# A change to a kernel

A Trainium2 kernel in raw Bass. Each change is traced through the code before it is run; then its result is given, and at the end why.

## The inputs

From the reference program:

~~~python
D_MODEL = 1024
BATCH = 1
SEQ = 512
DEPTH = 1
DEC_BATCH = 8
DEC_SEQ = 1
PAST_LEN = 1024
PAGE_SIZE = 128
MIX_WIDTH = D_MODEL
MLA_WIDTH = D_MODEL // 2
POOL_WIDTH = MIX_WIDTH - MLA_WIDTH
MLA_HEADS = 4
V_HEAD = MLA_WIDTH // MLA_HEADS
QK_NOPE = 128
QK_ROPE = 64
Q_LORA = 384
KV_LORA = 256
MLA_SCALE = (QK_NOPE + QK_ROPE) ** -0.5
Q_BLOCK = 128
POOL_WINDOWS = (2, 4, 8, 16)
POOL_GROUPS = len(POOL_WINDOWS)
POOL_GROUP_W = POOL_WIDTH // POOL_GROUPS
POOL_STATE = max(POOL_WINDOWS) - 1
N_MEM = 256
MEM_HEADS = 4
MEM_HEAD_DIM = D_MODEL // MEM_HEADS
MEM_SCALE = MEM_HEAD_DIM ** -0.5
D_FF = -(-8 * D_MODEL // (3 * 256)) * 256
IN_WIDTH = Q_LORA + KV_LORA + QK_ROPE + POOL_WIDTH
ROPE_THETA = 10000.0
EPS = 1e-6
kernel_name = "hymba_mla_pool_memxattn_step"
~~~

The reference program's inputs, by name, type and shape:

~~~text
x_prompt: float32 [1, 512, 1024]
x_sample: float32 [8, 1, 1024]
mem_prompt: float32 [1, 256, 1024]
cache_kv_latent: float32 [1, 80, 128, 256]
cache_k_rope: float32 [1, 80, 128, 64]
cache_pool: float32 [1, 8, 15, 512]
cache_mem_k: float32 [1, 8, 256, 4, 256]
cache_mem_v: float32 [1, 8, 256, 4, 256]
page_table: int32 [8, 8]
norm_mix: float32 [1, 1024]
w_in: float32 [1, 1024, 1216]
q_norm: float32 [1, 384]
w_uq: float32 [1, 384, 768]
kv_norm: float32 [1, 256]
w_uk: float32 [1, 256, 4, 128]
w_uv: float32 [1, 256, 4, 128]
w_pool: float32 [1, 4, 128, 128]
pool_scale: float32 [1, 512]
w_out: float32 [1, 1024, 1024]
norm_x: float32 [1, 1024]
mem_norm: float32 [1, 1024]
w_xq: float32 [1, 1024, 1024]
w_mk: float32 [1, 1024, 1024]
w_mv: float32 [1, 1024, 1024]
w_xo: float32 [1, 1024, 1024]
norm_ffn: float32 [1, 1024]
w_gate: float32 [1, 1024, 2816]
w_up: float32 [1, 1024, 2816]
w_down: float32 [1, 2816, 1024]
norm_final: float32 [1024]
~~~

## The kernel

This version passes the check below. Parts that the changes do not touch are left out, as marked.

~~~python
from contextlib import ExitStack
import numpy as np
import concourse.bass as bass
from concourse import mybir
F32 = mybir.dt.float32
F32R = mybir.dt.float32r
I32 = mybir.dt.int32
U32 = mybir.dt.uint32
ALU = mybir.AluOpType
ACT = mybir.ActivationFunctionType
AX = mybir.AxisListType.X
P = 128
# ... lines 13 to 15 left out
NB = 8
# ... lines 17 to 20 left out
NH = 4
# ... lines 22 to 29 left out
MD = 256
# ... lines 31 to 36 left out
MEM_SCALE = float(MD) ** -0.5
# ... lines 38 to 57 left out
MEM_TILES = ([("mm", j) for j in range(4)] + [("mv", 0, i) for i in (0, 1)] + [("mm", 4), ("mm", 5)] +
             [("mv", 1, i) for i in (0, 1)] + [("mm", 6), ("mm", 7)] + [("mv", h, i) for h in (2, 3) for i in (0, 1)])
# ... lines 60 to 70 left out
H_EARLY = 6
def weight_pieces():
    o = []
    for j in range(J0, NF):
        o += [("B11", j)] + [("B22", j - 1)] * (j > J0) + [("T2", j), ("T1", j), ("T3", j), ("B21", j), ("T4", j)]
    return o + [("B22", NF - 1)]
# ... lines 77 to 83 stand in the diff
ADDED = {1: 0, 2: 1, 3: 2, 6: 3}
class Order:
    def __init__(self, keys):
        self.at = {k: n for n, k in enumerate(keys)}
        assert len(self.at) == len(keys)
    def __getitem__(self, key):
# ... lines 90 to 92 left out
def bank_order():
# ... lines 94 to 136 left out
    def mem_scores(h):
        return [("cs", h, 0), ("cs", h, 1)]
    def mixed(h):
        return [("cpv", h, 0), ("cpv", h, 1)]
    def turned(h):
        return [("cpt", h, 0), ("cpt", h, 1)]
    for m in range(KD):
        o += [("xq", m, f) for f in (0, 1)]
        if m == 0:
            o += [("ssq", "nxs")]
        if m in (2, 4, 6):
            o += [("qt", m // 2 - 1)]
# ... lines 149 to 157 stand in the diff
        o += [("g", j, 0), ("g", j, 1)]
        if j == 0:
            o += [("ssq", "nf")]
        o += [("u", j, 0)]
        if j == 0:
            o += [("bf",)]
# ... lines 164 to 173 left out
def val_order():
    o = [("gT",), ("xsg",), ("xs1",)] + [("x1", c) for c in range(0, KD, 2)]
    o += [("ms", "n1"), ("n1d",), ("bc",)]
# ... lines 177 to 180 left out
    o += [("ms", "nkv"), ("nkd",)]
# ... lines 182 to 184 left out
    o += [("ms", "nq"), ("rq",)]
# ... lines 186 to 189 left out
    for n in range(len(us)):
        o += [("rs",) + v for v in us[n + 1:n + 2]] + [("negm",) + v for v in us[n + 3:n + 4]]
        if n == len(us) - 1:
            o += [("turned", 0)]
    for b in range(1, NB):
        if b in ADDED:
            o += [("xo1", ADDED[b], 0)]
        o += [("turned", b)]
    o += [("bias",), ("own_p",), ("spread_p",), ("xo1", 4, 0), ("rows",), ("xo1", 5, 0)]
    for n, m in enumerate(OUT_ORDER):
        o += [("xo1", m, f) for f in (0, 1) if f or m >= NFIRST]
        if n == MT_AT - 3:
# ... lines 202 to 209 stand in the diff
        if m == 4:
            o += [("T2", J0), ("T4", J0)]
        o += [("xo2", m, f) for f in (0, 1)]
    o += [("ms", "nf"), ("nfd",)]
    for j in range(J0):
        if j == 1:
# ... lines 216 to 236 left out
    for g in (0, 1):
        o += [("xo3", KD - 1, g), ("ms", "nz", g), ("z", g)] + [("zs",)] * g + [("yinv", g)]
        o += [("yout", t) for t in Y_GROUP[g] if t % 2 == 0]
    return o
def split_order():
# ... lines 242 to 260 left out
    o += [("mm", j) for j in range(4)] + [("mv", 0), ("mm", 4), ("mm", 5)] + pair("cpt", 0) + [("mv", 1)] + pair("cpv", 0)
    o += [("mm", 6), ("mm", 7)] + pair("cpt", 1) + [("mv", 2)] + pair("cpv", 1) + pair("cpt", 2) + [("mv", 3)]
# ... lines 263 to 270 left out
ROOTS = ["n1", "nkv", "nq", "mem", "nxs", "nx", "nf", "nz0", "nz1"]
# ... lines 272 to 274 left out
BY_LOW = ("ot", "py", "pt", "uvs", "mt", "xq", "mv", "cpt", "cpv", "cot")
BY_VALUE = {
    "ssq": lambda norm, *f: ("ms", norm) + f,
# ... lines 278 to 283 left out
def build(nc, a, consts, outs):
# ... lines 285 to 288 left out
    with ctx:
# ... lines 290 to 305 left out
        ident = keep("ident", [P])
# ... lines 307 to 312 left out
        ones = keep("ones", [P])
# ... lines 314 to 333 left out
        cols = keep("cols", [8, NB, NH])
        xsg = cols[:, 0:2].rearrange("p a b h -> p (a b h)").rearrange("p (c n) -> p c n", c=KD)
        n1_all = cols[:, 7].rearrange("p b h -> p (b h)")[:, 0:8]
        n1 = n1_all[:, 0:5]
        diag = keep("diag", [NB * NH])
# ... lines 339 to 454 left out
        rx = at("rx", [5], F32, o_tmp + 3584)
        x_scale = at("x_scale", [2, 4], F32, o_tmp + 3616)
        Sc = keep("Sc", [NB, 2, NH])
        Dc = keep("Dc", [NB, 2, NH])
        Pcs = keep("Pcs", [NB, 2, NH])
# ... lines 460 to 545 left out
        v_used = sem("v_used")
# ... lines 547 to 549 left out
        s_exp, c_exp = sem("s_exp"), sem("c_exp")
# ... lines 551 to 596 left out
        def freed(eng, key):
            if key[0] == "xt":
                copied(eng, key[1])
            elif key[0] in BY_LOW:
                eng.wait_ge(lo, SPLIT[key] + 1)
            elif key[0] in BY_REST:
                eng.wait_ge(rest_lo, REST[key] + 1)
            elif key[0] in BY_VALUE:
                eng.wait_ge(val, VAL[BY_VALUE[key[0]](*key[1:])] + 1)
            elif key[0] == "sc":
                eng.wait_ge(part_set, key[1] + 1)
            elif key[0] == "sx":
# ... lines 609 to 641 left out
        for key in MEM_TILES:
            if key[0] == "mm":
# ... lines 644 to 659 left out
        def used(eng, s):
# ... lines 661 to 666 left out
            elif s >= S_FFN:
                j, i = divmod(s - S_FFN, 2)
                full(eng, ("gu"[i], j, 1))
            elif s >= S_XO:
                full(eng, ("xo", s - S_XO, 1))
            elif s >= S_MEM:
                key = MEM_TILES[s - S_MEM]
                if key[0] == "mv" and key[2] == 0:
# ... lines 675 to 677 left out
            elif s >= S_XQ:
                full(eng, ("xq", s - S_XQ, 1))
            elif s >= S_OUT:
                full(eng, ("o", OUT_ORDER[s - S_OUT], 1))
            elif S_OUT0 <= s < S_UVS:
                full(eng, ("o", s - S_OUT0, 0))
            elif s >= S_UK:
# ... lines 685 to 696 left out
        def pair_free(eng, q):
            if q >= NPAIR:
                eng.wait_ge(product, q - NPAIR + 1)
            elif PAIR_AT[q] < 6:
# ... lines 701 to 703 left out
        def home_free(eng, s):
# ... lines 705 to 707 left out
            elif s >= SPL:
# ... lines 709 to 724 left out
        def spent(eng, g, i):
            eng.wait_ge(q_spent, 2 * g + i + 1)
# ... lines 727 to 737 left out
        def _(sp):
            def load_w(s):
                if S_DOWN <= s < S_DOWN + 2:
                    sp.wait_ge(piece_lo, PIECE["B22", NF - 2] + 1)
                elif s >= RAW:
                    sp.wait_ge(w_lo, 2 * (s - RAW + 1))
                k, n, parts = slots[s]
                view = wraw[:, s % RAW, 0:k * n].rearrange("p (k n) -> p k n", k=k)
                for c0, width, src in parts:
                    sp.dma_start(view[:, :, c0:c0 + width], src).then_inc(w_loaded[s % RAW], 16)
            sp.dma_start(ident[:, :], consts[:, 0:P]).then_inc(ident_in, 16)
            sp.dma_start(x_nat[0:NB, 4, :], a["x_sample"].rearrange("b t d -> (b t) d")).then_inc(xs_in, 16)
            for i in (0, 1):
                half = slice(i * 512, (i + 1) * 512)
                sp.dma_start(x_nat[:, 0:4, half], a["x_prompt"][0].rearrange("(t p) d -> p t d", p=P)[:, :, half]).then_inc(x_in[i], 16)
                load_w(i)
            c = P
            for t, n in ((perm, P), (mask, P)):
                sp.dma_start(t[:, :], consts[:, c:c + n]).then_inc(consts_in, 16)
                c += n
            sp.dma_start(wuk_raw[:, :, :], a["w_uk"][0].rearrange("(k p) h n -> p k (h n)", p=P)).then_inc(wuk_in, 16)
            sp.dma_start(cp_nat[0:NB * NST, :], a["cache_pool"][0].rearrange("b t c -> (b t) c")).then_inc(cp_in, 16)
            load_w(2)
            load_w(3)
            sp.dma_start(rope_c[:, :], consts[:, c:c + T]).then_inc(rope_in, 16)
            sp.dma_start(rope_s[:, :], consts[:, c + T:c + 2 * T]).then_inc(rope_in, 16)
            sp.dma_start(small[:, :], consts[:, c + 2 * T:]).then_inc(rope_in, 16)
            for i in range(NPG):
                rows = slice(i * P // NPG, (i + 1) * P // NPG)
                sp.dma_start(page_ids[rows, :], a["page_table"][:, i:i + 1].rearrange("b o -> o b")
                             .to_broadcast([P // NPG, NB]), allow_slow_non_contiguous=True).then_inc(ids_in, 16)
            sp.dma_start(o_pools[0, :, 0:NST - 1, :], a["cache_pool"][0, :, 1:NST, :]).then_inc(stored, 16)
            for s in range(4, S_OUT + 3):
                load_w(s)
            sp.wait_ge(lo, SPLIT["uvs",] + 1)
            def load_kv(n):
                src = a["cache_mem_k" if n < NB else "cache_mem_v"][0, n % NB]
                dst = kv_slot[(K_SLOT + V_SLOT)[n]]
                sp.dma_start(dst[:, :, :], src.rearrange("(p m) h d -> p m (h d)", m=2)).then_inc((k_in + v_in)[n], 16)
            for s in range(S_OUT + 3, S_XQ + 2):
                load_w(s)
                if s < S_OUT + 5:
                    t = s - S_OUT - 3
                    sp.dma_start(m_nat[:, t, :], a["mem_prompt"][0, t * P:(t + 1) * P, :]).then_inc(mem_in, 16)
                elif s < S_OUT + 8:
                    load_kv(s - S_OUT - 5)
            full(sp, ("o", KD - 1, 1))
            for b in range(3, 7):
                load_kv(b)
                load_w(S_XQ + b - 1)
            for s in range(S_XQ + 6, S_MEM + 2):
                load_w(s)
            for i in range(2, len(MEM_TILES) + 2):
                load_w(S_MEM + i)
                if i == 3:
# ... lines 793 to 809 stand in the diff
                elif j > J0 + 1:
                    sp.wait_ge(piece_lo, PIECE["B22", j - 2] + 1)
                for name, k0, k1, c in (("w_gate", 0, 4, WB), ("w_up", 0, 8, 2 * WB), ("w_gate", 4, 8, 0)):
                    dst = braw[(j - J0) % 2][:, c:c + (k1 - k0) * P].rearrange("p (k n) -> p k n", n=P)
                    sp.dma_start(dst, columns(a[name][0], j * P, k0, k1)).then_inc(b_loaded[(j - J0) % 2], 16)
            for s in range(S_XO + 2, NSLOT):
                if s == S_XO + 3:
                    full(sp, ("xo", 0, 0))
# ... lines 818 to 822 left out
                if s == S_DOWN + 6:
                    multiplied(sp, "B22", NF - 1)
                    sp.dma_start(g_row[:, :], a["norm_final"].rearrange("(o d) -> o d", o=1).to_broadcast([P, D])).then_inc(g_row_in, 16)
            for t in range(0, 5, 2):
                sp.wait_ge(val, VAL["yout", t] + 1)
                store_y(sp, t)
            sp.wait_ge(stored, 16 * 7)
            for i in (0, 1):
                sp.wait_ge(kv_st[i], 16 * NH)
            sp.wait_ge(y_st, 80)
        @block.gpsimd
        def _(gp):
# ... lines 835 to 839 left out
            gp.memset(ones[:, :], 1.0).then_inc(ones_set, 1)
            gp.wait_ge(ones_set, 1)
            def squares(norm, src, chunks, at_, acc=acc, sq=sq, between=None):
                prev = {"nkv": None, "nq": "nkv", "nx": "nq", "nf": "nx"}[norm]
# ... lines 844 to 908 left out
            def gather(b):
# ... lines 910 to 913 left out
                elif b == 2:
                    gp.wait_ge(lo, SPLIT["qr", 1, 1] + 1)
                elif b == 3:
                    full(gp, ("in", 9, 1))
                elif b == 4:
                    gp.wait_ge(pv_done, NH)
                elif b >= 5:
                    gp.wait_ge(val, VAL["turned", b - 4] + 1)
# ... lines 922 to 925 left out
            for n, (h, i) in enumerate(units()):
# ... lines 927 to 929 left out
                elif i < 2:
                    own_value = VAL["qr", 1, 1] + 1
                    gp.wait_ge(val, own_value)
                elif i == 2:
# ... lines 934 to 936 left out
                gp.tensor_scalar(inv_diag[i][:, :], ident[:, :], stat[:, 3, i:i + 1], 0.0, ALU.mult, ALU.add).then_inc(inv_placed, 1)
# ... lines 938 to 945 left out
            for t in (0, 1):
                gp.tensor_scalar(m_diag[:, t, :], ident[:, :], mem_ss[:, 2 + t:3 + t], 0.0, ALU.mult, ALU.add).then_inc(mem_placed, 1)
# ... lines 948 to 956 left out
                    rows = q_rows[h0:h0 + 1, b0_:b1_ + 1, :] if h0 == h1 else q_rows[h0:h1 + 1, b0_:b0_ + 1, :]
                    gp.dma_start(q_by[n % QBUF][:, 0:len(members), :], rows.rearrange("h b d -> (h b) d").unsqueeze(0)
                                 .to_broadcast([P, len(members), MD])).then_inc(q_in[n % QBUF], 16)
            def first_rows():
                broadcast_rows(0)
# ... lines 962 to 968 stand in the diff
            squares("nf", "xo2", range(KD), lambda c: xT[:, c, :])
        @block.scalar
        def _(act):
            splits = [0]
            def split_w(s):
# ... lines 974 to 979 left out
            def high(key, dst, src, scale=1.0):
                assert SPLIT[key] == splits[0], key
                splits[0] += 1
                act.activation(dst, src, ACT.Copy, scale=scale).then_inc(hi, 1)
            def after(key):
                act.wait_ge(val, VAL[key] + 1)
            def stage(key, dst, src):
                frees(act.activation(dst, src, ACT.Copy), key)
            def query_rows(h):
                after(("rx",))
                if h >= 2:
                    act.wait_ge(q_out[h - 2], 16)
                frees(act.activation(q_nat[0:NB, h % 2, :], full(act, ("qt", h))[0:NB, 0:MD], ACT.Copy, scale=rx[0:NB, 4:5]),
# ... lines 993 to 995 left out
            def roots(norm, t):
                after(("ms", norm))
# ... lines 998 to 1032 left out
            after(("ms", "n1"))
            act.activation(n1, n1, ACT.Sqrt).then_inc(root, 1)
            def turned_weights():
# ... lines 1036 to 1038 left out
                act.activation(copies[:, :, :, :], ident[:, :].rearrange("p (k x) -> p k x", x=SQ).unsqueeze(2)
                               .to_broadcast([P, P // SQ, P // SQ, SQ]), ACT.Copy).then_inc(copies_made, 1)
                act.activation(ident_r[:, :], ident[:, :], ACT.Copy).then_inc(mask_made, 1)
                act.activation(mask_r[:, :], mask[:, :], ACT.Copy, scale=1e-8).then_inc(mask_made, 1)
                act.activation(minus_r[:, :], ident[:, :], ACT.Copy, scale=-1.0).then_inc(mask_made, 1)
# ... lines 1044 to 1172 left out
            def exps(n):
# ... lines 1174 to 1176 left out
                frees(act.activation(prob[i][:, :], b[:, 0:(i + 1) * P], ACT.Exp, bias=stat[:, 1, i:i + 1],
                                     scale=q_scale[:, i:i + 1], accum_out=stat[:, 2, i:i + 1]), ("s", h, i))
# ... lines 1179 to 1193 left out
            for n, (h, i) in enumerate(us):
                b = full(act, ("pt", h, i))
                turned = b[:, 0:(i + 1) * P].rearrange("p (j q) -> p j q", j=i + 1)
                *most, (j0, j1, rows) = pt_parts(i)
                for k0, k1, r in most:
                    act.activation(PT_hi[h % 2][:, r, :], turned[:, k0:k1, :], ACT.Copy)
                high(("pt", h, i), PT_hi[h % 2][:, rows, :], turned[:, j0:j1, :])
# ... lines 1201 to 1220 left out
            act.activation(S[:, :, :].rearrange("p j t -> p (j t)"), accS, ACT.Exp, bias=srow[:, 5:6], scale=MLA_SCALE,
                           accum_out=srow[:, 6:7]).then_inc(s_exp, 1)
            act.activation(srow[0:SQ, 8:9], srow[0:SQ, 7:8], ACT.Exp, bias=srow[0:SQ, 5:6], scale=MLA_SCALE).then_inc(s_exp, 1)
# ... lines 1224 to 1227 left out
            for n, m in enumerate(OUT_ORDER):
# ... lines 1229 to 1238 left out
                if n == MT_AT:
                    for k in range(4):
                        b = full(act, ("mt", k))
                        act.activation(mT_hi[:, 2 * k, :], b[:, 0:NMEM], ACT.Copy, scale=gain(G_MEM + 2 * k))
                        high(("mt", k), mT_hi[:, 2 * k + 1, :], b[:, NMEM:2 * NMEM], gain(G_MEM + 2 * k + 1))
            for m in range(KD):
                split_w(S_XQ + m + 2)
                if m == 0:
                    roots("nxs", rx[:, 4:5])
# ... lines 1248 to 1251 left out
                if m == 6:
                    roots("nx", rx[:, 0:4])
# ... lines 1254 to 1262 left out
            def split_next(key):
                split_w(S_MEM + MEM_TILES.index(key) + 2)
            def key_tile(j):
                split_next(("mm", j))
                if j >= 4:
                    act.wait_ge(lo, SPLIT["mm", j - 4] + 1)
                    freed(act, ("mn", j // 2 - 2))
                stage(("mm", j), kv_T[:, j % 4, :], full(act, ("mm", j))[:, 0:NMEM])
                freed(act, ("mm", j))
                if j >= 4:
                    for ip in (0, 1):
                        full(act, ("cs", j // 2 - 2, ip))
                high(("mm", j), mk_hi[:, j // 2 % 2, j % 2, :], kv_T[:, j % 4, :])
            def key_rows(h):
                dst = staged()
                stage(("mn", h), dst, full(act, ("mn", h)).rearrange("p (t c) -> p t c", t=2))
                freed(act, ("mn", h))
                store(o_mk, h)
            def value_tile(h):
                if h:
                    split_next(("mv", h, 0))
                    split_next(("mv", h, 1))
                dst = staged()
# ... lines 1286 to 1292 stand in the diff
                act.wait_ge(v_staged, h + 1)
                store(o_mv, h)
            def cexps(h):
                after(("cnegm", h))
                if h >= 2:
                    full(act, ("cpt", h - 2, 1))
                for ip in (0, 1):
                    b = full(act, ("cs", h, ip))
                    for i in (0, 1):
                        c = 2 * ip + i
                        ins = act.activation(Pc[:, h % 2, ip, i, :], b[:, i * NMEM:(i + 1) * NMEM], ACT.Exp,
                                             bias=cstat[:, 1, h % 2, c:c + 1], scale=x_scale[:, 0, c:c + 1],
                                             accum_out=cstat[:, 2, h % 2, c:c + 1])
                    frees(ins, ("cs", h, ip))
            def turned(h):
                for mb in (0, 1):
                    b = full(act, ("cpt", h, mb))
# ... lines 1310 to 1316 stand in the diff
                    spent(act, 8, 1)
                else:
                    act.wait_ge(v_used, 4)
                for dc in (0, 1):
                    high(("cpv", h, dc), A_hi[:, 2 * h + dc, 0:TP], full(act, ("cpv", h, dc)))
            key_tile(0)
            query_rows(3)
            for j in (1, 2, 3):
                key_tile(j)
            split_next(("mv", 0, 0))
            split_next(("mv", 0, 1))
            cexps(0)
            key_rows(0)
# ... lines 1330 to 1337 stand in the diff
            value_tile(1)
# ... lines 1339 to 1344 stand in the diff
            cexps(3)
            key_rows(3)
            value_tile(2)
            mixed(1)
            turned(2)
            value_tile(3)
            mixed(2)
            turned(3)
            act.wait_ge(v_used, NB)
            act.activation(co_nat[:, :], accO[:, 0:MD], ACT.Copy).then_inc(co_set, 1)
            high(("cot",), by_chunk(A_hi), by_row(full(act, ("cot",))))
            mixed(3)
# ... lines 1357 to 1366 left out
            for m in range(KD):
                split_w(S_XO + m + 2)
                if m == 3:
                    act.activation(srow[0:1, 15:16], ones[0:1, 0:1], ACT.Sqrt).then_inc(root_ready, 1)
# ... lines 1371 to 1476 left out
            for m in range(KD):
# ... lines 1478 to 1480 left out
                if m == 4:
                    act.activation(y_first[0:1, :], ones[0:1, 0:1], ACT.Sqrt).then_inc(root_ready, 1)
# ... lines 1483 to 1487 left out
            for g, ts in enumerate(Y_GROUP):
                for i, t in enumerate(ts):
                    row_squares(t, 2, full(act, ("z", g))[:, i * P:(i + 1) * P])
                after(("ms", "nz", g))
# ... lines 1492 to 1495 left out
                act.activation(x_rows[:, t, :], x_rows[:, t, :], ACT.Copy, scale=y_rstd[:, t:t + 1]).then_inc(y_act, 1)
# ... lines 1497 to 1500 left out
        def _(dve):
# ... lines 1502 to 1546 left out
            dve.tensor_reduce(fold[:, :], ident[:, :].rearrange("p (g x) -> p x g", x=SQ), AX, ALU.add).then_inc(fold_set, 1)
# ... lines 1548 to 1577 left out
            value(("ms", "n1"), dve.tensor_scalar(n1, n1, 1.0 / D, EPS, ALU.mult, ALU.add))
            dve.wait_ge(root, ROOTS.index("n1") + 1)
            step(dve.reciprocal(n1, n1))
            for t in range(4):
                dve.tensor_scalar(n1_diag[:, t, :], ident[:, :], n1[:, t:t + 1], None, ALU.mult)
            value(("n1d",), dve.tensor_scalar(n1_diag_s[0:NB, :], ident[0:NB, 0:NB], n1[0:NB, 4:5], None, ALU.mult))
# ... lines 1584 to 1591 left out
            def evicted(m):
                key = IN_TILES[m]
                for f, (c0, c1) in enumerate(HALF):
                    if key[0] == "cq":
                        dst = cq[:, key[1], c0:c1]
                    elif key[0] == "ckv":
                        dst = cT[:, key[1], c0:c1]
                    elif key[0] == "krx":
# ... lines 1600 to 1612 left out
            for m in range(10):
# ... lines 1614 to 1626 left out
                if m == 4:
# ... lines 1628 to 1638 left out
                    value(("ms", "nkv"), dve.tensor_scalar(n1[:, 0:4], b[:, 0:4], 1.0 / KVL, EPS, ALU.mult, ALU.add))
# ... lines 1640 to 1642 left out
                    for t in range(4):
                        dve.tensor_scalar(n1_diag[:, t, :], ident[:, :], n1[:, t:t + 1], None, ALU.mult)
                    value(("nkd",), dve.tensor_scalar(n1_diag_s[0:NB, :], ident[0:NB, 0:NB], n1[0:NB, 4:5], None, ALU.mult))
# ... lines 1646 to 1670 left out
            value(("ms", "nq"), dve.tensor_scalar(rq[:, :], full(dve, ("ssq", "nq"))[:, 0:4 + NB], 1.0 / QL, EPS, ALU.mult, ALU.add))
# ... lines 1672 to 1697 left out
            dve.tensor_tensor(cols[:, 0], qls[:, 0], over_heads(cT[:, 0, TP:T]), ALU.mult)
            dve.tensor_tensor(cols[:, 1], qls[:, 1], over_heads(cT[:, 1, TP:T]), ALU.mult)
            step(dve.tensor_tensor(cols[:, 2], qrs[:, :, :], over_heads(kr[:, TP:T]), ALU.mult))
            step(dve.tensor_tensor(cols[:, 0], cols[:, 0], cols[:, 1], ALU.add))
            value(("sprod",), dve.tensor_tensor(cols[:, 0], cols[:, 0], cols[:, 2], ALU.add))
# ... lines 1703 to 1726 left out
            def turn_first(part):
# ... lines 1728 to 1730 left out
                elif part == 1:
                    turn_pages(3, 6)
                else:
                    full(dve, ("s", NH - 1, 3))
                    turn_pages(6, 8)
                    value(("turned", 0), dve.transpose(turned_r[:, 0].rearrange("p j k t -> p (j k t)"),
# ... lines 1737 to 1741 left out
            for n, (h, i) in enumerate(us):
# ... lines 1743 to 1747 left out
                turned = b[:, 0:(i + 1) * P].rearrange("p (j q) -> p j q", j=i + 1)
                *most, (j0, j1, rows) = pt_parts(i)
                dve.wait_ge(hi, SPLIT["pt", h, i] + 1)
                for k0, k1, r in most:
                    rest(PT_lo[h % 2][:, r, :], turned[:, k0:k1, :], PT_hi[h % 2][:, r, :])
                low(("pt", h, i), PT_lo[h % 2][:, rows, :], turned[:, j0:j1, :], PT_hi[h % 2][:, rows, :])
# ... lines 1754 to 1767 left out
            def turn(b):
# ... lines 1769 to 1772 left out
                value(("turned", b), dve.transpose(turned_r[:, b % 2].rearrange("p j k t -> p (j k t)"),
# ... lines 1774 to 1791 left out
            value(("own_p",), dve.tensor_scalar(diag[0:SQ, :], ident[0:SQ, 0:SQ], srow[0:SQ, 8:9], None, ALU.mult))
# ... lines 1793 to 1820 left out
            for n, m in enumerate(OUT_ORDER):
# ... lines 1822 to 1830 left out
                if n == MT_AT - 3:
                    dve.wait_ge(mem_sq, 2)
                    value(("ms", "mem"), dve.tensor_scalar(mem_ss[:, 2:4], mem_ss[:, 0:2], 1.0 / D, EPS, ALU.mult, ALU.add))
# ... lines 1834 to 1843 left out
            def scores_of(g):
                for i, members in enumerate(SPREADS[g]):
                    slot_ = (2 * g + i) % QBUF
                    dve.wait_ge(q_in[slot_], 16 * ((2 * g + i) // QBUF + 1))
                    for n, (h, b) in enumerate(members):
                        keys = cached(dve, b)
                        for m2 in (0, 1):
                            ins = dve.tensor_tensor_reduce(
                                prod[:, :], keys[:, m2, h * MD:(h + 1) * MD], q_by[slot_][:, n, :],
                                1.0, 0.0, ALU.mult, ALU.add, Sc[:, b, m2, h:h + 1])
                            if (n, m2) != (len(members) - 1, 1):
                                step(ins)
                    ins.then_inc(q_spent, 1)
                    spent(dve, g, i)
# ... lines 1858 to 1860 left out
            for m in range(KD):
                split_w(S_XQ + m + 2)
                if m == 0:
                    b = full(dve, ("ssq", "nxs"))
                    step(dve.memset(rx[:, 4:5], 1.0))
                    value(("ms", "nxs"), dve.tensor_scalar(rx[0:NB, 4:5], b[0:NB, 0:1], 1.0 / D, EPS, ALU.mult, ALU.add))
                    dve.wait_ge(root, ROOTS.index("nxs") + 1)
                    value(("rx",), dve.reciprocal(rx[:, 4:5], rx[:, 4:5]))
# ... lines 1869 to 1872 left out
                        dve.tensor_copy(qcs[:, m, :], b[:, TH - NB:TH]).then_inc(qcs_set, 1)
                    low(("xq", m, f), q_lo[:, m, c0:c1], b[:, 0:c1 - c0], q_hi[:, m, c0:c1])
                if m == 6:
                    b = full(dve, ("ssq", "nx"))
                    value(("ms", "nx"), dve.tensor_scalar(rx[:, 0:4], b[:, 0:4], 1.0 / D, EPS, ALU.mult, ALU.add))
                    dve.wait_ge(root, ROOTS.index("nx") + 1)
# ... lines 1879 to 1885 stand in the diff
            def key_tile(j):
                split_next(("mm", j))
                low(("mm", j), mk_lo[:, j // 2 % 2, j % 2, :], kv_T[:, j % 4, :], mk_hi[:, j // 2 % 2, j % 2, :])
            def value_tile(h):
                if h:
                    split_next(("mv", h, 0))
                    split_next(("mv", h, 1))
                low(("mv", h), mv_lo[:, h % 2, :, :], full(dve, ("mv", h)).rearrange("p (t c) -> p t c", t=2), mv_hi[:, h % 2, :, :])
            def cmaxes(h):
                if h == 0:
                    dve.wait_ge(rx_made, 1)
                    own(("rxp",))
                for ip in (0, 1):
                    b = full(dve, ("cs", h, ip)).rearrange("p (i m) -> p i m", i=2)
                    step(dve.reduce_max(cstat[:, 0, h % 2, 2 * ip:2 * ip + 2], b, AX))
                value(("cnegm", h), dve.tensor_tensor(cstat[:, 1, h % 2, :], cstat[:, 0, h % 2, :], x_scale[:, 1], ALU.mult))
            def normalised(h):
                for ip in (0, 1):
                    freed(dve, ("cs", h, ip))
                step(dve.reciprocal(cstat[:, 3, h % 2, :], cstat[:, 2, h % 2, :]))
                p4 = Pc[:, h % 2].rearrange("p a b m -> p (a b) m")
                value(("cpn", h), dve.tensor_tensor(p4, p4, cstat[:, 3, h % 2, :].unsqueeze(2).to_broadcast([P, 4, NMEM]), ALU.mult))
            def turned(h):
                for mb in (0, 1):
                    low(("cpt", h, mb), PTc_lo[:, mb, :], full(dve, ("cpt", h, mb)), PTc_hi[:, mb, :])
            def mixed(h):
                for dc in (0, 1):
# ... lines 1913 to 1944 stand in the diff
            dve.wait_ge(vpad_set, 1)
# ... lines 1946 to 1954 stand in the diff
            value_tile(2)
            mixed(1)
            normalised(3)
            turned(2)
            value_tile(3)
            mixed(2)
            turned(3)
            low(("cot",), by_chunk(A_lo), by_row(full(dve, ("cot",))), by_chunk(A_hi))
            mixed(3)
# ... lines 1964 to 2026 left out
            def inverse_columns():
# ... lines 2028 to 2030 left out
                value(("ms", "nf"), dve.tensor_scalar(nf[:, 0:4], b[:, 0:4], 1.0 / D, EPS, ALU.mult, ALU.add))
                dve.wait_ge(root, ROOTS.index("nf") + 1)
                step(dve.reciprocal(nf[:, :], nf[:, :]))
                for t in range(4):
                    dve.tensor_scalar(nf_diag[:, t, :], ident[:, :], nf[:, t:t + 1], None, ALU.mult)
                value(("nfd",), dve.tensor_scalar(nf_diag_s[0:NB, :], ident[0:NB, 0:NB], nf[0:NB, 4:5], None, ALU.mult))
# ... lines 2037 to 2095 left out
            for j in range(J0, NF):
# ... lines 2097 to 2105 left out
                elif more:
# ... lines 2107 to 2167 left out
            for g, ts in enumerate(Y_GROUP):
# ... lines 2169 to 2172 left out
                value(("ms", "nz", g), dve.tensor_scalar(r, r, 1.0 / D, EPS, ALU.mult, ALU.add))
# ... lines 2174 to 2187 left out
        def _(pe):
            uses, order = [0], bank_order()
            def out(key):
                n = BANK[key]
                assert n == uses[0], key
                uses[0] += 1
                if n >= RING:
                    freed(pe, order[n - RING])
                return ps[:, n % RING]
            def filled(ins, key):
                ins.then_inc(bank_full[BANK[key] % RING], 1)
            def after(key):
                pe.wait_ge(val, VAL[key] + 1)
# ... lines 2201 to 2219 left out
            def turn_x(t, c):
                return pe.transpose(xt[c][:, t * P:(t + 1) * P], x_nat[:, t, c * P:(c + 1) * P], ident[:, :])
            pe.wait_ge(mix_in, 16)
            filled(pe.transpose(b_gain[:, 0:KD], gains[0:KD, :], ident[0:KD, 0:KD]), ("gain",))
            pe.wait_ge(xs_in, 16)
            for c in range(KD):
                ins = pe.transpose(b_xs[:, c * NB:(c + 1) * NB], x_nat[0:NB, 4, c * P:(c + 1) * P], ident[0:NB, 0:NB])
# ... lines 2227 to 2265 left out
            for t in range(4):
                pe.matmul(b_bc[:, t * P:(t + 1) * P], ones[:, :], n1_diag[:, t, :], start=True, stop=True)
# ... lines 2268 to 2361 left out
            for t in range(4):
                pe.matmul(b[:, t:t + 1], acc[:, t * P:(t + 1) * P], ones[:, 0:1], start=True, stop=True)
            filled(pe.matmul(b[:, 4:4 + NB], ones[:, :], acc[:, TP:T], start=True, stop=True), ("ssq", "nq"))
# ... lines 2365 to 2456 left out
            filled(pe.matmul(out(("snew",))[0:SQ, 0:1], cols[:, 0].rearrange("p b h -> p (b h)"), ones[:, 0:1],
# ... lines 2458 to 2463 left out
            for n, (h, i) in enumerate(us):
# ... lines 2465 to 2477 left out
                elif n > len(us) - 3:
# ... lines 2479 to 2483 left out
            for r in (0, 1):
                ins = pe.transpose(b[0:SQ, r * P:(r + 1) * P], own_c[:, r].rearrange("p b h -> p (b h)"), ident[:, :])
            filled(ins, ("own",))
            def past_scores(b):
                bank = out(("sc", b))
                after(("turned", b))
# ... lines 2490 to 2522 left out
            pe.matmul(accO[0:SQ, 0:KVL], diag[0:SQ, :], own_nat[0:SQ, :], start=True, stop=False, skip_group_check=True)
# ... lines 2524 to 2569 left out
            def query_rows(h):
                b = out(("qt", h))
                pe.wait_ge(qcs_set, 2 * h + 2)
                for i in (0, 1):
                    ins = pe.transpose(b[0:NB, i * P:(i + 1) * P], qcs[:, 2 * h + i, :], ident[:, :])
                filled(ins, ("qt", h))
            for m in range(KD):
# ... lines 2577 to 2581 left out
                if m == 0:
                    b = out(("ssq", "nxs"))
                    pe.wait_ge(s_summed, 1)
                    filled(pe.matmul(b[0:NB, 0:1], s_acc[:, :], ones[:, 0:1], start=True, stop=True), ("ssq", "nxs"))
                if m in (2, 4, 6):
                    query_rows(m // 2 - 1)
                if m == 6:
                    b = out(("ssq", "nx"))
                    pe.wait_ge(sums, 2 * 2 + 2)
                    for t in range(4):
                        ins = pe.matmul(b[:, t:t + 1], accx[:, t * P:(t + 1) * P], ones[:, 0:1], start=True, stop=True)
                    filled(ins, ("ssq", "nx"))
            def key_tile(j):
                s = S_MEM + MEM_TILES.index(("mm", j))
                weights(s)
                tile(("mm", j), s, [(mT_hi[:, k, :], mT_lo[:, k, :]) for k in range(KD)], n=NMEM)
            def key_rows(h):
                b = out(("mn", h))
                for i in (0, 1):
                    freed(pe, ("mm", 2 * h + i))
                    for t in (0, 1):
                        ins = pe.transpose(b[:, (2 * t + i) * P:(2 * t + i + 1) * P],
                                           kv_T[:, (2 * h + i) % 4, t * P:(t + 1) * P], ident[:, :])
                filled(ins, ("mn", h))
            def value_tile(h):
                b = out(("mv", h))
                for i in (0, 1):
                    s = S_MEM + MEM_TILES.index(("mv", h, i))
                    weights(s)
                    for t in (0, 1):
                        rows = slice(t * P, (t + 1) * P)
                        for k in range(4):
                            left, right = (mT_hi[:, 4 * i + k, rows], mT_lo[:, 4 * i + k, rows]), w(s, k, 0, MD)
                            first, last = (i, k, t) == (0, 0, 0), (i, k, t) == (1, 3, 1)
                            dst = b[:, t * MD:(t + 1) * MD]
                            pe.matmul(dst, left[0], right[0], start=first, stop=False, skip_group_check=True)
                            pe.matmul(dst, left[0], right[1], start=False, stop=False, skip_group_check=True)
                            ins = pe.matmul(dst, left[1], right[0], start=False, stop=last, skip_group_check=True)
                    if i == 0:
                        ins.then_inc(mv_half, 1)
                filled(ins, ("mv", h))
            def mem_scores(h):
                split(("mm", 2 * h + 1))
                for ip in (0, 1):
                    b = out(("cs", h, ip))
                    for i in (0, 1):
                        q = slice((2 * ip + i) * P, (2 * ip + i + 1) * P)
                        for dc in (0, 1):
                            c = 2 * h + dc
                            ins = mm3(b[:, i * NMEM:(i + 1) * NMEM], (q_hi[:, c, q], q_lo[:, c, q]),
                                      (mk_hi[:, h % 2, dc, :], mk_lo[:, h % 2, dc, :]), dc == 0, dc == 1)
                    filled(ins, ("cs", h, ip))
            def turned(h):
                after(("cpn", h))
                for mb in (0, 1):
                    b = out(("cpt", h, mb))
                    for i in range(4):
                        ins = pe.transpose(b[:, i * P:(i + 1) * P], Pc[:, h % 2, i // 2, i % 2, mb * P:(mb + 1) * P], ident[:, :])
                    filled(ins, ("cpt", h, mb))
            def mixed(h):
                split(("cpt", h, 1))
                split(("mv", h))
                for dc in (0, 1):
                    b = out(("cpv", h, dc))
                    for mb in (0, 1):
                        c = slice(dc * P, (dc + 1) * P)
                        ins = mm3(b, (mv_hi[:, h % 2, mb, c], mv_lo[:, h % 2, mb, c]),
                                  (PTc_hi[:, mb, :], PTc_lo[:, mb, :]), mb == 0, mb == 1)
                    filled(ins, ("cpv", h, dc))
            def cached_values(b):
                values_b = cached(pe, NB + b)
                if b == 0:
                    after(("cpnorm",))
                for m2 in (0, 1):
                    for h in range(NH):
                        c = b * VW + (m2 * NH + h) * NB
                        ins = pe.matmul(accO[h * SQ:(h + 1) * SQ, 0:MD], Pv_pad[:, c:c + SQ], values_b[:, m2, h * MD:(h + 1) * MD],
                                        start=(b == 0 and m2 == 0), stop=(b == NB - 1 and m2 == 1), skip_group_check=True)
                ins.then_inc(v_used, 1)
            split(("mt", 3))
            key_tile(0)
            query_rows(3)
            for j in (1, 2, 3):
                key_tile(j)
            mem_scores(0)
# ... lines 2667 to 2702 stand in the diff
            cached_values(6)
            turned(3)
            cached_values(7)
            split(("cpv", 2, 1))
            weights(S_XO)
            b0_ = out(("xo", 0, 0))
# ... lines 2709 to 2715 left out
            for d in (0, 1):
                ins = pe.transpose(b[:, d * P:(d + 1) * P], co_nat[:, d * P:(d + 1) * P], ident[:, :])
            filled(ins, ("cot",))
            mixed(3)
# ... lines 2720 to 2726 left out
            for j in range(J0 - 1):
                for i, key in enumerate(("g", "u")):
                    s = S_FFN + 2 * j + i
                    weights(s)
                    for f, (c0, c1) in enumerate(HALF):
# ... lines 2732 to 2735 left out
                        if (j, i, f) == (0, 0, 1):
                            b = out(("ssq", "nf"))
                            pe.wait_ge(sums, 8)
                            for t in range(4):
                                pe.matmul(b[:, t:t + 1], acc[:, t * P:(t + 1) * P], ones[:, 0:1], start=True, stop=True)
                            filled(pe.matmul(b[0:NB, 4:5], acc[:, TP:T], ones[:, 0:1], start=True, stop=True), ("ssq", "nf"))
                        if (j, i, f) == (0, 1, 0):
                            b = out(("bf",))
                            after(("nfd",))
                            for t in range(4):
                                pe.matmul(b[:, t * P:(t + 1) * P], ones[:, :], nf_diag[:, t, :], start=True, stop=True)
                            filled(pe.matmul(accO[:, 0:NB], ones[0:NB, :], nf_diag_s[0:NB, :], start=True, stop=True), ("bf",))
# ... lines 2748 to 2792 left out
            def turn_rows(key, t, chunks):
                n, c = rows_of(t), t * P
                b = out(key)
                for i, m in enumerate(chunks):
                    ins = pe.transpose(b[0:n, i * P:(i + 1) * P], xT[:, m, c:c + n], ident[:, :])
                filled(ins, key)
            def turn_last(g):
                b = out(("z", g))
                for i, t in enumerate(Y_GROUP[g]):
                    n, c = rows_of(t), t * P
                    ins = pe.transpose(b[0:n, i * P:(i + 1) * P], xT[:, KD - 1, c:c + n], ident[:, :])
# ... lines 2804 to 2827 left out
            for f, (c0, c1) in enumerate(HALF):
                b = out(("d", KD - 1, f))
                for part, (k0, k1) in enumerate(DPART):
# ... lines 2831 to 2837 left out
                    elif f == 0 and part == 1:
# ... lines 2839 to 2841 left out
                    elif f == 1 and part == 0:
# ... lines 2843 to 2853 left out
def constants():
# ... lines 2855 to 2865 left out
    rcnt = np.ones((4, 16), f)
# ... lines 2867 to 2889 left out
~~~

## The check

Each version is built for the chip and then run in the instruction-level simulator with its race detector on. The run must end, and the outputs must be finite and agree with the reference within bounds. A version can fail by a data race, a semaphore race, a deadlock, NaN or inf, wrong values, a read of memory that it has not written, or a refusal by the build. The simulator fills memory that was never written with NaN and refuses most reads of bytes that still belong to an earlier tile.

## Change 1, to the kernel above

~~~diff
--- before.py
+++ after.py
@@ -77,7 +77,7 @@
 SPREADS = [[[(0, 0), (0, 1)], [(0, 2)]], [[(0, 3), (0, 4)], [(0, 5), (0, 6)]],
            [[(1, 0), (1, 1)], [(1, 2)]], [[(1, 3), (1, 4)], [(1, 5), (1, 6)]],
            [[(2, 0), (2, 1)], [(2, 2)]], [[(2, 3), (2, 4)], [(2, 5), (2, 6)]],
-           [[(0, 7), (1, 7)], [(2, 7)]], [[(3, 0), (3, 1)], [(3, 2), (3, 3)]],
+           [[(3, 0), (3, 1)], [(3, 2), (3, 3)]], [[(0, 7), (1, 7)], [(2, 7)]],
            [[(3, 4), (3, 5)], [(3, 6), (3, 7)]]]
 QBUF = 4
 K_SLOT, V_SLOT = [0, 1, 2, 3, 5, 4, 6, 7], [2, 7, 4, 6, 8, 9, 2, 7]
@@ -149,9 +149,9 @@
         if m == 6:
             o += [("ssq", "nx")]
     o += [("mm", 0), ("qt", 3)] + [("mm", j) for j in (1, 2, 3)]
-    o += mem_scores(0) + [("mn", 0)] + [("mv", 0), ("mm", 4), ("cmxt",), ("mm", 5), ("cmxb",)]
-    o += mem_scores(1) + [("mn", 1)] + turned(0) + [("mv", 1), ("ctot",)] + mixed(0) + [("mm", 6), ("mm", 7)]
-    o += mem_scores(2) + [("mn", 2)] + turned(1) + mem_scores(3) + [("mn", 3), ("mv", 2)] + mixed(1)
+    o += mem_scores(0) + [("mn", 0), ("mv", 0), ("mm", 4), ("mm", 5)]
+    o += mem_scores(1) + [("mn", 1)] + turned(0) + [("mv", 1)] + mixed(0) + [("mm", 6), ("cmxt",), ("mm", 7), ("cmxb",)]
+    o += mem_scores(2) + [("mn", 2), ("ctot",)] + turned(1) + mem_scores(3) + [("mn", 3), ("mv", 2)] + mixed(1)
     o += turned(2) + [("mv", 3)] + mixed(2) + turned(3) + [("xo", 0, 0), ("cot",)] + mixed(3)
     o += [("xo", m, f) for m in range(KD) for f in (0, 1) if m or f]
     for j in range(J0 - 1):
@@ -202,8 +202,8 @@
             o += [("ms", "mem")]
         if n == MT_AT - 2:
             o += [("memn",)]
-    o += [("ms", "nxs"), ("rx",), ("ms", "nx"), ("rxp",), ("cnegm", 0), ("cmx",), ("cdiag",), ("cpn", 0), ("cdif",), ("csum",)]
-    o += [("cnegm", 1), ("cpn", 1), ("cpnorm",), ("cnegm", 2), ("cnegm", 3), ("cpn", 2), ("cpn", 3)]
+    o += [("ms", "nxs"), ("rx",), ("ms", "nx"), ("rxp",), ("cnegm", 0), ("cpn", 0), ("cnegm", 1), ("cmx",), ("cdiag",)]
+    o += [("cpn", 1), ("cdif",), ("csum",), ("cnegm", 2), ("cpnorm",), ("cnegm", 3), ("cpn", 2), ("cpn", 3)]
     for m in range(KD):
         if m == 3:
             o += [("T13", J0)]
@@ -793,17 +793,17 @@
                     full(sp, ("xq", KD - 1, 1))
                     load_kv(7)
                 if i == 8:
-                    spent(sp, 7, 1)
+                    spent(sp, 6, 1)
                     load_kv(NB)
-                elif i in (9, 10, 11):
+                elif i in (11, 12, 13):
                     spent(sp, 8, 1)
-                    load_kv(NB + i - 8)
-                elif i in (12, 13):
+                    load_kv(NB + i - 10)
+                elif i in (14, 15):
                     full(sp, ("cs", 1, 1))
-                    load_kv(NB + i - 8)
-                elif i in (14, 15):
-                    sp.wait_ge(v_used, i - 13)
-                    load_kv(NB + i - 8)
+                    load_kv(NB + i - 10)
+                elif i in (16, 17):
+                    sp.wait_ge(v_used, i - 15)
+                    load_kv(NB + i - 10)
             def load_b(j):
                 if j == J0 + 1:
                     sp.wait_ge(w_lo, 2 * S_DOWN)
@@ -962,7 +962,7 @@
                 broadcast_rows(1)
             squares("nx", "xo1", range(KD), lambda c: xT[:, c, :], accx, sqx, between=first_rows)
             for g in range(2, len(SPREADS)):
-                if g == 3:
+                if g == 5:
                     full(gp, ("ssq", "nx"))
                     gp.memset(Pv_pad[:, :], 0.0).then_inc(vpad_set, 1)
                 broadcast_rows(g)
@@ -1286,7 +1286,7 @@
                 b = full(act, ("mv", h)).rearrange("p (t c) -> p t c", t=2)
                 act.activation(dst, b, ACT.Copy).then_inc(v_staged, 1)
                 if h == 0:
-                    spent(act, 7, 1)
+                    spent(act, 6, 1)
                 else:
                     freed(act, ("cpv", h - 2, 1)) if h >= 2 else None
                 high(("mv", h), mv_hi[:, h % 2, :, :], b)
@@ -1310,7 +1310,7 @@
                     if h and mb == 0:
                         full(act, ("cpv", h - 1, 1))
                     if h == 0 and mb == 0:
-                        spent(act, 7, 1)
+                        spent(act, 6, 1)
                     high(("cpt", h, mb), PTc_hi[:, mb, :], b)
             def mixed(h):
                 if h < 2:
@@ -1330,8 +1330,6 @@
             value_tile(0)
             key_tile(4)
             key_tile(5)
-            after(("cdif",))
-            act.activation(Pcs[:, :, :, :], Dc[:, :, :, :], ACT.Exp, scale=MEM_SCALE).then_inc(c_exp, 1)
             cexps(1)
             key_rows(1)
             turned(0)
@@ -1339,6 +1337,8 @@
             mixed(0)
             key_tile(6)
             key_tile(7)
+            after(("cdif",))
+            act.activation(Pcs[:, :, :, :], Dc[:, :, :, :], ACT.Exp, scale=MEM_SCALE).then_inc(c_exp, 1)
             cexps(2)
             key_rows(2)
             turned(1)
@@ -1879,7 +1879,7 @@
                     step(dve.reciprocal(rx[:, 0:4], rx[:, 0:4]))
                     dve.tensor_scalar(x_scale[:, 0], rx[:, 0:4], MEM_SCALE, None, ALU.mult).then_inc(rx_made, 1)
                     value(("rxp",), dve.tensor_scalar(x_scale[:, 1], rx[:, 0:4], -MEM_SCALE, None, ALU.mult))
-                if m >= 3:
+                if 3 <= m < 7:
                     scores_of(m - 3)
             def split_next(key):
                 split_w(S_MEM + MEM_TILES.index(key) + 2)
@@ -1913,32 +1913,37 @@
                     low(("cpv", h, dc), A_lo[:, 2 * h + dc, 0:TP], full(dve, ("cpv", h, dc)), A_hi[:, 2 * h + dc, 0:TP])
             for j in range(4):
                 key_tile(j)
-                if j == 3:
-                    split_next(("mv", 0, 0))
-                scores_of(5 + j)
+                if j < 3:
+                    scores_of(4 + j)
+            split_next(("mv", 0, 0))
             cmaxes(0)
+            split_next(("mv", 0, 1))
+            value_tile(0)
+            key_tile(4)
+            key_tile(5)
+            normalised(0)
+            scores_of(7)
+            cmaxes(1)
+            turned(0)
+            value_tile(1)
+            scores_of(8)
             value(("cmx",), dve.tensor_reduce(cols[:, 3], Sc[:, :, :, :].rearrange("p b j h -> p b h j"), AX, ALU.max))
-            split_next(("mv", 0, 1))
+            mixed(0)
+            key_tile(6)
             b = full(dve, ("cmxt",))
             top = cols[0:NB * NH, 2].rearrange("p b h -> p (b h)")[:, 0:1]
             frees(dve.reduce_max(top, b[0:NB * NH, 0:P], AX), ("cmxt",))
             freed(dve, ("cmxt",))
             value(("cdiag",), dve.tensor_scalar(diag[0:NB * NH, :], ident[0:NB * NH, 0:NB * NH], top, None, ALU.mult))
-            value_tile(0)
-            normalised(0)
-            key_tile(4)
-            key_tile(5)
+            normalised(1)
+            key_tile(7)
             b = full(dve, ("cmxb",))
             frees(dve.tensor_copy(cols[:, 3].rearrange("p b h -> p (b h)"), b[:, 0:NB * NH]), ("cmxb",))
             freed(dve, ("cmxb",))
             value(("cdif",), dve.tensor_tensor(Dc[:, :, :, :], Sc[:, :, :, :], inner(cols[:, 3], 2), ALU.subtract))
             dve.wait_ge(c_exp, 1)
             value(("csum",), dve.tensor_reduce(cols[:, 6], Pcs[:, :, :, :].rearrange("p b j h -> p b h j"), AX, ALU.add))
-            cmaxes(1)
-            turned(0)
-            value_tile(1)
-            normalised(1)
-            mixed(0)
+            cmaxes(2)
             ins = dve.reciprocal(cols[:, 7].rearrange("p b h -> p (b h)"), full(dve, ("ctot",))[:, 0:NB * NH])
             frees(ins, ("ctot",))
             freed(dve, ("ctot",))
@@ -1946,9 +1951,6 @@
             own_column = Pv_pad[:, 0:NB * (VW + 1)].rearrange("p (b x) -> p b x", x=VW + 1)[:, :, 0:VW]
             value(("cpnorm",), dve.tensor_tensor(own_column.rearrange("p b (j h c) -> p b j h c", j=2, h=NH)[:, :, :, :, 0],
                                                  Pcs[:, :, :, :], inner(cols[:, 7], 2), ALU.mult))
-            key_tile(6)
-            key_tile(7)
-            cmaxes(2)
             turned(1)
             cmaxes(3)
             normalised(2)
@@ -2667,36 +2669,36 @@
             key_rows(0)
             value_tile(0)
             key_tile(4)
-            b = out(("cmxt",))
-            after(("cmx",))
-            filled(pe.transpose(b[0:NB * NH, 0:P], cols[:, 3].rearrange("p b h -> p (b h)"), ident[:, :]), ("cmxt",))
             key_tile(5)
-            b = out(("cmxb",))
-            after(("cdiag",))
-            filled(pe.matmul(b[:, 0:NB * NH], ones[0:NB * NH, :], diag[0:NB * NH, :], start=True, stop=True), ("cmxb",))
             mem_scores(1)
             key_rows(1)
             turned(0)
             value_tile(1)
+            mixed(0)
+            key_tile(6)
+            b = out(("cmxt",))
+            after(("cmx",))
+            filled(pe.transpose(b[0:NB * NH, 0:P], cols[:, 3].rearrange("p b h -> p (b h)"), ident[:, :]), ("cmxt",))
+            key_tile(7)
+            b = out(("cmxb",))
+            after(("cdiag",))
+            filled(pe.matmul(b[:, 0:NB * NH], ones[0:NB * NH, :], diag[0:NB * NH, :], start=True, stop=True), ("cmxb",))
+            mem_scores(2)
+            key_rows(2)
             b = out(("ctot",))
             after(("csum",))
             filled(pe.matmul(b[:, 0:NB * NH], ones[:, :], cols[:, 6].rearrange("p b h -> p (b h)"), start=True, stop=True), ("ctot",))
-            mixed(0)
-            key_tile(6)
-            key_tile(7)
-            cached_values(0)
-            mem_scores(2)
-            key_rows(2)
-            cached_values(1)
             turned(1)
             mem_scores(3)
             key_rows(3)
+            cached_values(0)
+            cached_values(1)
+            value_tile(2)
+            mixed(1)
             cached_values(2)
             cached_values(3)
-            value_tile(2)
-            mixed(1)
+            turned(2)
             cached_values(4)
-            turned(2)
             value_tile(3)
             cached_values(5)
             mixed(2)
~~~

### Trace

1. The hunks, in order.
- SPREADS: groups 6 and 7 swap. Group 6 is now (3,0)..(3,3); group 7 is (0,7),(1,7),(2,7).
- `bank_order`: `cmxt`, `cmxb`, `ctot` move later in the PSUM ring.
- `val_order`: `cpn 0`, `cnegm 1` and others are reordered.
- SP: the V loads move to i = 8, 11-13, 14-15, 16-17, and the first waits on group 6.
- GpSimd: the `Pv_pad` memset moves from g==3 to g==5.
- Act `value_tile(0)` and `turned(0)`: `spent(7,1)` becomes `spent(6,1)`.
- Act: the `Pcs` exp moves after `key_tile(7)`.
- DVE: `scores_of` is spread out, and cmx through cpnorm are delayed.
- PE: the cmx/ctot matmuls and `cached_values` are delayed.

2. Is every score group still computed once, in order? `3 <= m < 7` gives groups 0-3. `if j < 3: scores_of(4 + j)` gives 4, 5, 6, followed by `scores_of(7)` and `scores_of(8)`. That makes nine groups, ascending, so `q_spent` still reaches 2g+i+1 in order. Group 8 uses q_by slots 0 and 1, after group 6. All 32 (h,b) pairs are present. Closed.

3. Which K slots are free at `spent(6,1)`? K_SLOT puts b=0..3 in slots 0..3. Their last reads are (3,0)..(3,3), which are group 6 now and were group 7 before. V0 goes to slot 2, K of b=2, so its wait at i=8 is exact. V1 (slot 7), V2 (slot 4, K of b=5) and V3 (slot 6, K of b=6) wait on `spent(sp, 8, 1)`, after the last readers (3,7), (3,5), (3,6). Closed.

4. Are the V indices right? MEM_TILES has 16 entries, so i runs 2..17. i=11,12,13 load NB+1..3, i=14,15 load NB+4,5, and i=16,17 load NB+6,7 with `v_used` at 1 and 2. V6 replaces V0 in slot 2 and V7 replaces V1 in slot 7, so both thresholds fit. V4 and V5 keep `full(sp, ("cs", 1, 1))`. The old PE order placed `cmxb` before that bank; any ordering after the scores that this gave still comes from SP's earlier `spent(8,1)`.

5. Can SP's new waits starve the splits? At i=8, tiles 0..8 are issued before the wait. DVE reaches `scores_of(6)` after `key_tile(2)`, which splits tile 4. At i=11, tiles up to 11 are issued. DVE's `value_tile(1)` splits tiles 10 and 11 and then runs `scores_of(8)`; tile 12 is split only in `key_tile(6)`, afterwards. At i=16, S_XO is issued before `v_used >= 1`; `cached_values(0)` needs V0, `cpnorm` (after DVE's `key_tile(7)`, which splits tile 13) and PE's `key_rows(3)` prefix, whose own weights end at tile 11. No cycle.

6. Does PE match `bank_order`? PE runs mm4, mm5, cs1, mn1, cpt0, mv1, cpv0, mm6, cmxt, mm7, cmxb, cs2, mn2, ctot, cpt1, cs3, mn3, mv2, cpv1, cpt2, mv3, cpv2. The list is the same, so `assert n == uses[0]` holds.

7. Does DVE match `val_order`? DVE gives cnegm0, cpn0, cnegm1, cmx, cdiag, cpn1, cdif, csum, cnegm2, cpnorm, cnegm3, cpn2, cpn3. This is equal to the list. The split order (mm4, mm5, cpt0, mv1, cpv0, mm6, mm7, cpt1, mv2) also agrees on Act and DVE.

8. Is there a cycle through cmx? DVE issues cmx after `scores_of(8)`, before `mixed(0)`. PE needs cmx only after `key_tile(6)`. Then `cdiag` follows DVE's `key_tile(6)`, whose high half needs PE's mm6, already issued. PE mm7 needs tile 11, split earlier. DVE `key_tile(7)` needs Act's high half; Act reaches it with no wait on cdif. Then come cmxb, the DVE copy, cdif, Act exp, `c_exp` and csum. PE meanwhile issues cs2 and mn2, whose weights need mm4 and mm5 only. `cmaxes(2)` waits on those, and PE's `after(("csum",))` is met before it. No cycle.

9. Can the ring block that path? RING is defined in a line left out. Numbering mm0=0, qt3=1, then cs10=11, mn1=13, cpt0=14-15, mv1=16, cpv0=17-18, mm6=19, cmxt=20, mm7=21, cmxb=22, cs2=23-24, mn2=25, ctot=26. With six banks cs20 reuses cpv00, freed by DVE `mixed(0)`, before cdiag. cs21 reuses cpv01, mn2 reuses mm6 (freed by Act) and ctot reuses cmxt (freed by DVE before cdiag). cs30 reuses cs20, freed by Act `cexps(2)` after cnegm2, which DVE sets before it waits for ctot. Seven banks only loosen this.

10. Is early Act work tied to DVE? `cexps(1)` needs cnegm1. DVE gets there through `normalised(0)` (Act `cexps(0)` done) and `scores_of(7)`, which needs nothing from `cexps(1)`. DVE `turned(0)` then follows `cmaxes(1)`, and Act's `turned(0)` follows `cexps(1)`. Act's `mixed(0)` waits on `spent(8,1)`, set by DVE before its own `mixed(0)`. Closed.

11. Are buffers reused safely? `cexps(2)` rewrites Pc[0] after `full(act, ("cpt", 0, 1))`. `cmaxes(2)` rewrites cstat parity 0 after `normalised(0)` waited for cs 0 to be freed, and `cmaxes(3)` does so for parity 1 after `normalised(1)`. mk[0] and mk[1] are guarded by the full waits on cs0 and cs1.

12. Same-engine reads on DVE: the Trainium skill's Vector page says the DRAIN does not make a read-after-write safe. cmx reads Sc after `spent(dve,g,i)`; cdiag reads `top` after `freed(dve, ("cmxt",))`; cdif reads cols[:,3] after `freed(dve, ("cmxb",))`; cpnorm follows `freed(dve, ("ctot",))`. csum reads Pcs after `c_exp`. cols[:,3] is overwritten only after the full wait on cmxt, so the PE read is complete.

13. What did the old order imply that is now lost? cnegm0 used to follow group 8; now Act's `cexps(0)`, `key_rows(0)` and `value_tile(0)` come before groups 7 and 8 and its `value_tile(1)` before group 8, and DVE writes mv_lo and PTc_lo before group 8. Does any of Pc, the staging rows, mv_hi[1] or PTc lie over K slots 4-7 or q_by? The addresses are in lines left out. A K slot is 2·1024·4 = 8 KiB. mv_hi with mv_lo is 8 KiB if 4-byte, and PTc likewise, which would fit in slots 0, 1 or 3; the explicit wait tracks the (3,3) group in both versions, consistent with those slots. Not provable from the print, and it is the main residual risk.

14. GpSimd: group 6 now needs head 3's rows, which Act's `query_rows(3)` stores after `key_tile(0)`, ahead of DVE's need after `key_tile(2)`. The waits inside `broadcast_rows` are left out. Moving the memset later keeps its `full(gp, ("ssq", "nx"))`, and DVE still waits on `vpad_set`. All four q_by slots were already filled by groups 0 and 1 before that wait, so earlier broadcasts of 3 and 4 touch nothing new.

15. accO: `cached_values` still runs b=0..7 in order, with start only at b=0. Act's `v_used` 4 for `mixed(2)` is met before `turned(2)` on PE.

16. Forecast: every printed order, index and threshold agrees and no cycle appears. The riskiest new access is Act's write to mv_hi/PTc_hi before group 8, closed by `spent(act, 6, 1)` as far as the slots can be inferred. The most likely failure otherwise is a data race through an unseen overlay. A pass is expected.

Verdict before the run: it passes the check (chance of passing: 75 in 100).

### Result

The version passed the check.

## Why change 1 passed

A near version deadlocked:

~~~text
DeadlockException: Deadlock detected!
simulate(): machine quiescent with 6 timeline(s) still parked — deadlock:
  Core 0: ACT waits for DVE, DVE waits for ACT.
  Core 0: ACT is stuck at I-1768 (EventSemaphore, just before kernel.py:1303): val (Sem119) is 117 and must be >= 118. DVE I-4042 (TensorTensor, kernel.py:1901) would add 1, but comes 6 instructions after I-4032, where DVE is stuck; 218 more instructions would add to it.
  Core 0: DVE is stuck at I-4032 (TensorTensor, kernel.py:1519): hi (Sem120) is 100 and must be >= 101. ACT I-1781 (Activation, kernel.py:983) would add 1, but comes 9 instructions after I-1768, where ACT is stuck; 66 more instructions would add to it.
[cut]
~~~

From that version to this one:

~~~diff
--- before.py
+++ after.py
@@ -1924,6 +1924,6 @@
             normalised(0)
             scores_of(7)
+            cmaxes(1)
             turned(0)
-            cmaxes(1)
             value_tile(1)
             scores_of(8)
~~~

The reordered DVE stream could most easily have broken at `cmaxes(1)`, the sole producer of `("cnegm", 1)`.

ACT runs `cexps(1)`, which opens with `after(("cnegm", h))`, and only later runs `turned(0)`, whose `high(("cpt", h, mb), ...)` raises `hi`. DVE's `turned(0)` calls `low(("cpt", h, mb), ...)`, which takes `PTc_hi` as an input. DVE must therefore publish `("cnegm", 1)` before it enters `turned(0)`. Here it runs `normalised(0)`, `scores_of(7)`, `cmaxes(1)`, `turned(0)`.

`cmaxes(1)` can finish in that place. It needs the `("cs", 1, ip)` banks, which PE fills in `mem_scores(1)` before its own `turned(0)`, and nothing from ACT's `cexps(1)`.

The near version called `turned(0)` first. Its message shows ACT parked with `val` at 117, needing 118, and DVE parked with `hi` at 100, needing 101. Each missing increment lies behind the other engine's wait, 6 instructions ahead on DVE and 9 on ACT.

The deciding rule comes from the code: each engine meets its waits in its own program order, so a wait's producer may not stand behind a wait for work that the waiter does only after that wait. The message confirms it. `val_order` cannot catch the fault, because moving `cmaxes(1)` past `turned(0)` leaves the order of `val` increments unchanged.

On a chip. No chip run of this version is shown, and a pass in the simulator leaves that open.

The trace in hindsight. The forecast was right. Step 10 decided it: "DVE `turned(0)` then follows `cmaxes(1)`, and Act's `turned(0)` follows `cexps(1)`" is exactly the order that the near version broke. The tile counts of step 5, the ring numbers 0 to 26 of step 9 and the 13 `val` keys of step 7 recount correctly.

Step 9 took six banks for `RING`, whose definition is left out. Step 13 guessed which K slots `mv_hi` and `PTc_hi` overlay, and step 14 left open the waits inside `broadcast_rows`. The pass settles these doubts for the simulator only; it does not show the addresses or the value of `RING`.

To carry over. When blocks are reordered on one engine of a kernel with cross-engine counters, list for each moved block the values it publishes, and check that the engine publishes them before its first wait on work that the consumer does only after reading them. A builder check on the order of one counter's keys does not cover this.
